# A change to a kernel

A Trainium2 kernel in raw Bass. Each change is traced through the code before it is run; then its result is given, and at the end why.

## The inputs

From the reference program:

~~~python
D_MODEL = 1024
BATCH = 1
SEQ = 256
DEPTH = 2
CONV_DIM = 512
CONV_WIDTH = 3
RET_HEADS = 4
RET_HEAD_DIM = 128
RET_DIM = RET_HEADS * RET_HEAD_DIM
GLA_HEADS = 4
GLA_KEY_HEAD_DIM = 64
GLA_VAL_HEAD_DIM = 128
GLA_KEY_DIM = GLA_HEADS * GLA_KEY_HEAD_DIM
GLA_VAL_DIM = GLA_HEADS * GLA_VAL_HEAD_DIM
GLA_GATE_RANK = 16
GLA_GATE_TAU = 16.0
N_BRANCHES = 3
CHUNK = 64
D_FF = (((8 * D_MODEL + 2) // 3 + 255) // 256) * 256
ROPE_BASE = 10000.0
EPS = 1e-6
IN_COLS = 3 * CONV_DIM + 4 * RET_DIM + 2 * GLA_KEY_DIM + 2 * GLA_VAL_DIM + GLA_GATE_RANK + N_BRANCHES * D_MODEL
GRID_W = 64
CTX_LEN = 256
CONV_K = 31
MLSTM_HEADS = 4
MLSTM_DIM = 1024
MLSTM_HEAD_DIM = MLSTM_DIM // MLSTM_HEADS
MLSTM_CHUNK = 64
M_INIT = -1e30
ATTN_HEADS = 8
ATTN_KV_HEADS = 2
ATTN_GROUP = ATTN_HEADS // ATTN_KV_HEADS
ATTN_HEAD_DIM = 64
ATTN_DIM = ATTN_HEADS * ATTN_HEAD_DIM
KV_DIM = ATTN_KV_HEADS * ATTN_HEAD_DIM
Q_BLOCK = 128
ROPE_THETA = 10000.0
D_FF_2 = 2816
FFN_CONV_K = 3
N_BRANCH = 3
def setup_inputs(seed=0):
    out = dict(first_inputs(seed))
    for name, value in second_inputs(seed + 1).items():
        if name != "x":
            out[name + "_2"] = value
    return out
def setup_inputs(seed=0):
    import zlib
    import numpy as np
    out = dict(_drawn_inputs(seed))
    spreads = {}
    factors = {'ada_b_2': 4.141,
     'norm1_w_2': 8.0,
     'norm2_w_2': 8.0,
     'branch_gate_b_2': 8.0,
     'conv_dw_b_2': 8.0,
     'conv_ln_w_2': 8.0,
     'conv_ln_b_2': 8.0,
     'mlstm_norm_w_2': 8.0,
     'q_norm_w_2': 8.0,
     'k_norm_w_2': 8.0,
     'ffn_conv_b_2': 8.0}
    for name, (base, spread) in spreads.items():
        noise = np.random.default_rng([zlib.crc32(name.encode()), seed]).standard_normal(out[name].shape)
        drawn = base * np.exp(spread * noise) if base else spread * noise
        out[name] = jnp.asarray(drawn.astype(out[name].dtype))
    for name, factor in factors.items():
        out[name] = (out[name] * factor).astype(out[name].dtype)
    return out
~~~

## The kernel

This version passes the check below. Parts that the changes do not touch are left out, as marked.

~~~python
import numpy as np
import concourse.bass as bass
from concourse import mybir
from concourse.alu_op_type import AluOpType as ALU
F32 = mybir.dt.float32
F32R = mybir.dt.float32r
I32 = mybir.dt.int32
ACT = mybir.ActivationFunctionType
AX_X = mybir.AxisListType.X
P = 128
D = 1024
KD = D // P
SEQ = 256
T2 = 2 * SEQ
X_PIECES = 4
CTX, LAT = (0, SEQ), (SEQ, T2)
DEPTH = 2
EPS = 1e-6
CONV = 512
RH, RD = 4, 128
GH, GK, GV = 4, 64, 128
GTAU = 16.0
RANK = 16
FF = 2816
NFF = FF // P
FF_HALF = NFF // 2
CONV_K = 31
PAD = CONV_K // 2
MH, MD = 4, 256
AH, AKV, AD = 8, 2, 64
AG = AH // AKV
GRID_W = 64
M_INIT = -1e30
GLA_LEVELS = [64, 32, 16, 8, 4, 2, 1]
N_LEV = len(GLA_LEVELS) + 2
UNIT = 8
RAW, SPLIT = 3, 4
MODS = 6
ADA_LAYER = MODS * KD
ADA_UNITS = DEPTH * ADA_LAYER
ADA_SLOTS = 6
ADA_COLS = D // 4
GATES = list(range(3 * KD))
POST1, MID1, PRE1 = 3 * KD, 3 * KD + 1, 3 * KD + 2
FFNS = list(range(3 * KD + 3, 3 * KD + 3 + NFF))
POST2, MID2, PRE2 = FFNS[-1] + 1, FFNS[-1] + 2, FFNS[-1] + 3
N_PLACES = PRE2 + 1
def spread(n, places):
    out = [0] * N_PLACES
    for i in range(n):
        out[places[i * len(places) // n]] += 1
    return out
def ada_places(l):
    counts = spread(18, GATES[2:])
    for place, n in ((POST1, 2), (MID1, 2), (PRE1, 2)):
        counts[place] += n
    for place, n in enumerate(spread(20 if l < DEPTH - 1 else 24, FFNS[:NFF - 4])):
        counts[place] += n
    if l < DEPTH - 1:
        counts[POST2] += 2
        counts[MID2] += 2
    assert sum(counts) == ADA_LAYER
    at, n = [], l * ADA_LAYER
    for more in counts:
        at.append(list(range(n, n + more)))
        n += more
    return at
ADA_AT = [ada_places(_l) for _l in range(DEPTH)]
ROWS_AT, TURN_AT, MOD_AT = {}, {}, {}
for _l in range(DEPTH):
    _free = 0
    for _place, _units in enumerate(ADA_AT[_l]):
        for _u in _units:
            if _u % KD == KD - 1 and _place < POST2:
                _next = [p for p in GATES + FFNS if p > _place and p >= _free]
                ROWS_AT[_l, _next[0]] = TURN_AT[_l, _next[1]] = MOD_AT[_l, _next[2]] = _u // KD
                _free = _next[2]
class Tile:
    def __init__(self, name, array, layer, rows, cols):
        self.name, self.array, self.layer, self.rows, self.cols = name, array, layer, rows, cols
        self.k = len(rows)
        self.wide = len(cols) // P
def span(start, n=P):
    return list(range(start, start + n))
def stream_tiles():
    full = list(range(KD))
    out = []
    def put(name, array, layer, cols, rows=None):
        out.append(Tile(name, array, layer, full if rows is None else rows, cols))
    cu, cb, cc, rq, rk, rv, rg, gq, gk, gv, gr, ga, gates = np.cumsum(
        [0, CONV, CONV, CONV, 512, 512, 512, 512, 256, 256, 512, 512, RANK]).tolist()
    for l in range(DEPTH):
        for i in range(2):
            put("gq", "w_in", l, span(gq + i * P))
            put("gk", "w_in", l, span(gk + i * P))
        put("ga", "w_in", l, span(ga, RANK) + [-1] * (P - RANK))
        for h in range(RH):
            put("rq", "w_in", l, span(rq + h * P))
            put("rk", "w_in", l, span(rk + h * P))
        for v in range(2):
            put("rv", "w_in", l, span(rv + 256 * v, 256))
        for v in range(2):
            put("gv", "w_in", l, span(gv + 256 * v, 256))
        for i in range(4):
            put("cu", "w_in", l, span(cu + i * P))
            put("cc", "w_in", l, span(cc + i * P))
# ... lines 107 to 109 left out
        for i in range(4):
            put("gr", "w_in", l, span(gr + i * P))
        for b, name in enumerate(("w_branch_a", "w_branch_b", "w_branch_c")):
            for f in range(KD):
                put("gate", "w_in", l, span(gates + b * D + f * P))
                put("branch", name, l, span(f * P), list(range(4)))
        for f in range(KD):
            put("out", "w_out", l, span(f * P))
        for t in range(NFF):
            put("ffg", "w_ffn_gate", l, span(t * P))
            put("ffu", "w_ffn_up", l, span(t * P))
        for f in range(KD):
            put("ffd", "w_ffn_down", l, span(f * P), list(range(NFF)))
    cu, mq, mk, mv, mo, mg, aq, ak, av, bg = np.cumsum([0, 2 * CONV, D, D, D, D, 16, 512, 128, 128]).tolist()
    pair = [span(j * AD, AD) + span((j + AG) * AD, AD) for j in range(AG)]
# ... lines 125 to 162 left out
def att_steps(l):
    return [(q, j, g, T2 if q >= 2 else SEQ) for q in range(0 if l < DEPTH - 1 else 2, 4)
            for j in range(AG) for g in range(AKV)]
def att_before(l):
    return sum(len(att_steps(i)) for i in range(l))
EARLY = 3
TAPS1 = [0, 6, 11, 16, 21, 26, CONV_K]
def mixer2(l):
    out = [("c", 0), ("c", 1), ("glu", 0), ("c", 2), ("c", 3), ("taps", (0, 0, CONV_K)), ("glu", 2),
           ("q", 0), ("q", 1), ("q", 2), ("q", 3), ("k", 0)]
    fill = [[("v", 0)], [("mg", 0)], [("vturn", 0), ("gturn", 0), ("gate", (0, 0))], [("mq", 0), ("glsg", 0)],
            [("mk", 0)], [("mv", 0)], [("gate", (0, f)) for f in range(1, EARLY)]]
    out.append(("qsq", 0))
    for j in range(AG + 3):
        if j <= AG:
            out.append(("qsum", j))
        if j < AG:
            out.append(("qsq", j + 1))
        if j >= 2:
            out.append(("qrot", j - 2))
        out += fill[j]
        if 1 <= j <= AG + 1:
            out.append(("qscale", j - 1))
        if j:
            out.append(("taps", (2, TAPS1[j - 1], TAPS1[j])))
    out.append(("gsum", 0))
    n = len(att_steps(l)) + 2
    ln_at = {0: 0, 1: 1, 4: 2, 6: 3}
    conv = []
    for f in range(KD + 1):
        if f < KD:
            conv += [("gate", (0, f))] if f >= EARLY + 2 else []
            conv.append(("branch", (0, f)))
        if f:
            conv.append(("merge", (0, f - 1)))
    placed = 0
    for i in range(n):
        out.append(("att", i))
        if i in ln_at:
            out.append(("ln", ln_at[i]))
            out += [("gate", (0, EARLY + ln_at[i]))] if ln_at[i] < 2 else []
        if i > 6:
# ... lines 205 to 207 left out
    def merges(*fs):
        return [(s, (1, f)) for f in fs for s in ("gate", "branch", "merge")]
    out += [("rows", 0)] + merges(0)
    for h in range(MH):
        out += [("mscore", h), ("mmax", (h, 0)), ("em", (h, 0)), ("warg", (h, 0, 0)), ("warg", (h, 0, 1)),
                ("wmul", (h, 0, 0)), ("warg", (h, 0, 2)), ("wmul", (h, 0, 1)), ("wmul", (h, 0, 2))]
        out.append(("mo", h))
        out += [("mv", h)] if h else []
        out += [("acc", (h, 0, 0)), ("warg", (h, 0, 3)), ("acc", (h, 0, 1)), ("wmul", (h, 0, 3)),
# ... lines 217 to 222 left out
        out += [("mq", h + 1)] if h + 1 < MH else [("gate", (2, 1))]
        out.append(("hsq", h))
        out += [("mk", h + 1)] if h + 1 < MH else []
        out.append(("hout", h))
    for f in range(KD):
        out += [("gate", (2, f + 1))] if 1 <= f < KD - 1 else []
        out += [("branch", (2, f)), ("merge", (2, f))]
    return out
TILES = stream_tiles()
N_BLOCKS = sum(t.k * t.wide for t in TILES)
N_UNITS = N_BLOCKS // UNIT
# ... lines 234 to 238 left out
    def put(block):
        nonlocal n
        blocks[n // UNIT, :, n % UNIT, :block.shape[1]] = block
        n += 1
# ... lines 243 to 259 left out
def vector_layout():
    at, out = 0, {}
    def put(name, n):
        nonlocal at
        out[name] = (at, n)
        at += n
# ... lines 266 to 273 left out
    for l in range(DEPTH):
# ... lines 275 to 284 left out
        put(("k_norm_w_2", l), 1)
        put(("ffn_conv_w_2", l), 3 * 2 * NFF)
        put(("ffn_conv_b_2", l), 2 * NFF)
        put(("ada_b_2", l), 6 * KD)
    put("c", 2 * KD)
    return out, at
VEC, N_VEC = vector_layout()
def pack_vectors(inputs):
    vec = np.zeros((P, N_VEC), np.float32)
    def columns(a):
        return np.ascontiguousarray(a.reshape(-1, P).T)
# ... lines 296 to 311 left out
CONST_PARTS = [("ones", P), ("ident", P), ("rot_ret", P), ("rot_att", P), ("upto", P), ("from", P),
               ("one64", P), ("cos_ax", SEQ), ("sin_ax", SEQ), ("head_row", MH * P), ("inv_freq", 1)]
CONST = {}
for _name, _n in CONST_PARTS:
    CONST[_name] = (sum(n for _, n in CONST_PARTS[:len(CONST)]), _n)
N_CONST = sum(n for _, n in CONST_PARTS)
N_DECAY = RH * 3 * P
def constants():
    c = np.zeros((P, N_CONST), np.float32)
    def at(name):
        return c[:, CONST[name][0]:CONST[name][0] + CONST[name][1]]
    p, n = np.arange(P)[:, None], np.arange(P)[None, :]
    at("ident")[:] = p == n
    def rotation(half):
        r = np.zeros((P, P), np.float32)
        for base in range(0, P, 2 * half):
            for i in range(half):
                r[base + half + i, base + i] = -1.0
                r[base + i, base + half + i] = 1.0
        return r
# ... lines 332 to 342 left out
    at("cos_ax")[:] = np.tile(np.cos(ang).T, (4, 1))
    at("sin_ax")[:] = np.tile(np.sin(ang).T, (4, 1))
# ... lines 345 to 347 left out
    at("inv_freq")[:, 0] = np.tile((10000.0 ** (-np.arange(half, dtype=np.float32) / half)).astype(np.float32), 2)
    decay = np.zeros((P, RH, 3, P), np.float32)
    for h in range(RH):
        log_g = np.log(1.0 - 2.0 ** (-5.0 - h))
        for b, off in enumerate((0, P, 0)):
            diff = n + off - p
            decay[:, h, b, :] = np.where(diff >= 0, np.exp(log_g * np.maximum(diff, 0)), 0.0)
    masks = np.zeros((P, len(GLA_LEVELS) + 1, P), np.int32)
    for i, m in enumerate(GLA_LEVELS):
        masks[:, i, :] = (p // (2 * m) == n // (2 * m)) & (p % (2 * m) < m) & (n % (2 * m) >= m)
    masks[:, -1, :] = p == n
    return c, decay.reshape(P, N_DECAY), masks.reshape(P, -1)
class Expect:
    def __init__(self, engine):
        self.engine, self.seen = engine, {}
    def need(self, sem, more=1):
        self.seen[sem.name] = self.seen.get(sem.name, 0) + more
        self.engine.wait_ge(sem, self.seen[sem.name])
    def later(self, sem, more):
        self.seen[sem.name] = self.seen.get(sem.name, 0) + more
        return self.seen[sem.name]
class Chain:
    def __init__(self, engine, sem):
        self.engine, self.sem, self.n = engine, sem, 0
    def do(self, instruction):
        instruction.then_inc(self.sem, 1)
        self.n += 1
        return self.n
    def settle(self, n=None):
        self.engine.wait_ge(self.sem, self.n if n is None else n)
FEW, MANY = [0, 1], [0, 1, 3, 4, 5, 6, 7]
class Place:
    def __init__(self):
        self.first_out, self.first_block, self.outs = [], [], []
        self.bank, self.before, last_out = [], [], {}
        out = block = 0
        for t in TILES:
            self.first_out.append(out)
            self.first_block.append(block)
            n = 1
            if t.wide == 2:
                n = 2 if t.array == "w_in" else T2 // P
            self.outs.append(n)
            pool = MANY if t.name in ("fa", "fg", "fd") or t.array == "w_out_2" else FEW
            for i in range(out, out + n):
                at = pool[(pool.index(self.bank[-1]) + 1) % len(pool)] if i and self.bank[-1] in pool else pool[0]
                self.bank.append(at)
                self.before.append(last_out.get(at, 0))
                last_out[at] = i + 1
            out += n
            block += t.k * t.wide
        self.free, ends = [None] * N_UNITS, 0
        for i, t in enumerate(TILES):
            b0, b1 = self.first_block[i], self.first_block[i] + t.k * t.wide
            for u in range(b0 // UNIT, (b1 - 1) // UNIT + 1):
# ... lines 403 to 409 left out
PLACE = Place()
FFN2_AT = [next(i for i, t in enumerate(TILES) if t.name == "fa" and t.layer == l) for l in range(DEPTH)]
def load_order():
    tile_of = {}
    for i, t in enumerate(TILES):
        if t.array == "w_in" or t.array in ("w_branch_a", "w_branch_b", "w_branch_c", "w_out") or t.name in ("ffu", "ffd"):
            tile_of.setdefault((t.layer, t.name), []).append(i)
    def unit_after(i):
        return (PLACE.first_block[i] + TILES[i].k * TILES[i].wide - 1) // UNIT - 1
    order = [(n - RAW - SPLIT, 0, n) for n in range(N_UNITS)]
    for l in range(DEPTH):
        def at(place):
            if place in GATES:
                return unit_after(tile_of[l, "branch"][place])
            if place < FFNS[0]:
                return unit_after(tile_of[l, "out"][KD - 1])
            if place in FFNS:
                return unit_after(tile_of[l, "ffu"][place - FFNS[0]])
            return unit_after(tile_of[l, "ffd"][KD - 1])
# ... lines 429 to 433 left out
LOADS = load_order()
def mixer_stack_kernel(nc, stream, vectors, consts, decay, gla_masks, positions, x_in, ctx_in, out):
    names = set()
    class Region:
        def __init__(self, start, size):
            self.at, self.end = start, start + size
        def put(self, name, shape, dtype=F32):
            size = 4 * int(np.prod(shape[1:]))
            size += -size % 32
            assert self.at + size <= self.end, (name, self.at + size - self.end)
            assert name not in names
            names.add(name)
            t = nc.alloc_sbuf_tensor_at(name, shape, dtype, offset=self.at)
            self.at += size
            return t
        def view(self):
            return Region(self.at, self.end - self.at)
        def part(self, size):
            self.at += size
            assert self.at <= self.end
            return Region(self.at - size, size)
# ... lines 455 to 473 left out
    RY = sbuf.part(8 * NFF * SEQ)
    RE = sbuf.view()
# ... lines 476 to 574 left out
    def c_(name):
        return cst[:, CONST[name][0]:CONST[name][0] + CONST[name][1]]
    def v_(name, l, i=0, n=1):
        return vec[:, VEC[name, l][0] + i:VEC[name, l][0] + i + n]
    ident, ones = c_("ident"), c_("ones")
    def query_squares(j):
        return pt_sb[:, 0, :] if j % 2 else a_sq[:, :]
    def query_roots(j):
        return p_sb[:, 0, :] if j % 2 else sd[:, :]
    def gate_rows(b, f):
        return wgt[:, f, :] if b == 0 and f < EARLY else gate_sb[:, f % 2, :]
    banks = [nc.alloc_psum_tensor(f"bank{i}", [P, T2], F32) for i in range(8)]
    STAT, X = banks[2], banks[3:8]
    def sem(name):
        return nc.alloc_semaphore(name)
# ... lines 590 to 598 left out
    tile_done = sem("tile_done")
    tile_out = sem("tile_out")
# ... lines 601 to 659 left out
    def spans(direction, tile, c0):
        own = tile * P
        if direction == 0:
            lo = max(own, c0)
            return [(lo, T2)], own if own >= c0 else None
        if tile < 2:
            if c0:
                return [(SEQ, T2)], None
            return ([(0, T2)] if tile == 1 else [(0, P), (SEQ, T2)]), own
        return [(SEQ, own + P)], own
    ORDER = {0: [0, 1, 2, 3], 1: [1, 0, 3, 2]}
    def hull(ranges):
        return ranges[0][0], ranges[-1][1]
    with nc.Block() as block:
# ... lines 674 to 681 left out
            def load(unit):
                if unit >= RAW:
                    sp.wait_ge(lo_ready, unit - RAW + 1)
                sp.dma_start(raw[:, unit % RAW, :], stream[ADA_UNITS + unit]).then_inc(raw_loaded[unit % RAW], 16)
            def load_modulation(unit):
                l, i, slot = unit // ADA_LAYER, unit % ADA_LAYER, unit % ADA_SLOTS
                if i >= ADA_SLOTS:
                    sp.wait_ge(ada_used, unit - ADA_SLOTS + 1)
                else:
                    sp.wait_ge(y_rows, 2 * RH * l + (RH if slot < ADA_SLOTS - 1 else 2 * RH))
                    sp.wait_ge(gla_o_out, GH * (l + 1))
                sp.dma_start(ada_raw[slot], stream[unit].rearrange("p (a n) -> p a n", n=SEQ))\
                    .then_inc(ada_loaded[slot], 16)
# ... lines 695 to 711 left out
        def _(pool):
            step = RAW * SPLIT
            def low_part(unit, ordinal):
                pool.wait_ge(hi_ready, ordinal)
                nc.gpsimd.tensor_tensor(w_lo[:, unit % SPLIT, :], raw[:, unit % RAW, :], w_hi[:, unit % SPLIT, :],
                                        ALU.subtract).then_inc(lo_ready, 1)
            with pool.Fori(0, N_UNITS // step) as i:
                for j in range(step):
                    low_part(j, i * step + (j + 1))
            for unit in range(N_UNITS // step * step, N_UNITS):
                low_part(unit, unit + 1)
        @block.tensor
        def _(pe):
            E = Expect(pe)
            at = {"tile": 0, "unit": -1, "stat": 0, "rows": 0}
            def wait_unit(u):
                if u > at["unit"]:
                    pe.wait_ge(lo_ready, u + 1)
                    at["unit"] = u
            def bank_of(n):
                if PLACE.before[n]:
                    pe.wait_ge(tile_out, PLACE.before[n])
                return banks[PLACE.bank[n]]
            def product(x_hi, x_lo, c0, c1, count=1, fresh=None, late=None, more=1):
                for i_tile in range(count):
                    t, n, b = TILES[at["tile"]], PLACE.first_out[at["tile"]], PLACE.first_block[at["tile"]]
                    acc = bank_of(n)[:, c0:c1]
                    for k in range(t.k):
# ... lines 740 to 749 left out
                        if k == t.k - 1:
                            last.then_inc(tile_done, 1)
                        elif i == UNIT - 1:
                            last.then_inc(unit_used, 1)
                    at["tile"] += 1
            def values(first, count=1):
                for _ in range(count):
                    t, n, b = TILES[at["tile"]], PLACE.first_out[at["tile"]], PLACE.first_block[at["tile"]]
                    for i in range(PLACE.outs[at["tile"]]):
                        acc = bank_of(n + i)[:, 0:2 * P]
                        c = first + i * P
                        for k in range(t.k):
# ... lines 762 to 766 left out
                            last = nc.tensor.matmul(acc, h_lo[:, k, c:c + P], wh, start=False, stop=k == t.k - 1)
                        last.then_inc(tile_done, 1)
                    at["tile"] += 1
            def row_sum(i, n, row, c0, c1, weights=ones):
                E.need(sq_ready)
                if i == 0:
                    if at["stat"]:
                        E.need(std_ready)
                    at["stat"] += 1
                last = nc.tensor.matmul(STAT[:, c0:c1], weights, row, start=i == 0, stop=i == n - 1)
                if i == n - 1:
                    last.then_inc(stat_ready, 1)
            def last_rows_sum(c0, c1):
                row_sum(0, 2, work[:, 0, c0:c1], c0, c1)
                E.need(sq_tile, KD)
                nc.tensor.matmul(STAT[:, c0:c1], ones, work[:, KD - 1, c0:c1], start=False, stop=True)\
                    .then_inc(stat_ready, 1)
            def norm_sum(k, c0, c1):
                row_sum(k, KD, work[:, k, c0:c1], c0, c1)
            def norm_sums(c0, c1):
                for k in range(KD):
                    norm_sum(k, c0, c1)
            def projected(x_hi, x_lo, c0, c1, cols, fresh, more=1):
                product(x_hi, x_lo, c0, c1, KD, fresh=fresh, more=more)
                last_rows_sum(*cols)
            def modulation_unit(unit):
                part, k, slot = unit // KD, unit % KD, unit % ADA_SLOTS
                acc = X[1 + part % 3]
                pe.wait_ge(ada_loaded[slot], 16 * (unit // ADA_SLOTS + 1))
                if unit == 0:
                    pe.wait_ge(silu_c_ready, 1)
                if k == 0 and part >= 3:
                    pe.wait_ge(ada_rows_out, part - 2)
                for j in range(4):
                    last = nc.tensor.matmul(acc[32 * j:32 * j + 2, 0:ADA_COLS], silu_c[:, k, :], ada_raw[slot][:, j, :],
                                            start=k == 0, stop=k == KD - 1)
                last.then_inc(ada_used, 1)
            def turn_modulation(part):
                pe.wait_ge(ada_rows_out, part + 1)
                pe.wait_ge(gla_o_out, GH * (part // MODS + 1))
                if part:
                    pe.wait_ge(mod_ready, part)
                for j in range(2):
                    last = nc.tensor.transpose(X[4][:, j * P:(j + 1) * P], ada_rows[:, j * P:(j + 1) * P], ident)
                last.then_inc(ada_turned, 1)
            def modulation_at(l, place):
                for unit in ADA_AT[l][place]:
                    modulation_unit(unit)
                if (l, place) in TURN_AT:
                    turn_modulation(TURN_AT[l, place])
            pe.wait_ge(ones_loaded, 16)
            c0, c1 = LAT
            for l in range(DEPTH):
                norm_sums(c0, c1)
                if l:
                    modulation_at(l - 1, PRE2)
                pe.wait_ge(cst_loaded, 16)
                outs = {}
# ... lines 825 to 911 left out
                product(y1_hi, y1_lo, 0, SEQ, KD, fresh=merged_ready)
                modulation_at(l, POST1)
                last_rows_sum(c0, c1)
                modulation_at(l, MID1)
                norm_sums(c0, c1)
                modulation_at(l, PRE1)
                for t in range(NFF):
                    product(h_hi, h_lo, c0, c1, 2, fresh=None if t else h_ready)
                    modulation_at(l, FFNS[t])
                product(hid_hi, hid_lo, 0, SEQ, KD, fresh=ff_ready)
                modulation_at(l, POST2)
                last_rows_sum(c0, c1)
                modulation_at(l, MID2)
            for l in range(DEPTH):
                c0 = 0 if l < DEPTH - 1 else SEQ
# ... lines 927 to 931 left out
                for step, i in mixer2(l):
# ... lines 933 to 969 left out
                    elif step == "gsum":
                        E.need(lsg_ready)
                        for t in range(4):
                            for d in range(2):
# ... lines 974 to 977 left out
                                else:
                                    parts = [(j, "ones") for j in (0, 1, *range(t + 1, 4))] + [(t, "from")]
                                for n, (j, name) in enumerate(parts):
                                    last = nc.tensor.matmul(X[4][:, (2 * t + d) * MH:(2 * t + d + 1) * MH], c_(name),
                                                            lsg[:, j, 8 * d + MH:8 * d + 2 * MH], start=n == 0,
# ... lines 983 to 1088 left out
        def _(act):
            E = Expect(act)
            C = Chain(act, act_chain)
            at = {"tile": 0, "unit": 0}
            def split_through(u):
                while at["unit"] <= min(u, N_UNITS - 1):
                    n = at["unit"]
                    act.wait_ge(raw_loaded[n % RAW], 16 * (n // RAW + 1))
                    if n >= SPLIT:
                        kind, count = PLACE.free[n - SPLIT]
                        act.wait_ge(tile_done if kind == "tile" else unit_used, count)
                    nc.scalar.activation(w_hi[:, n % SPLIT, :], raw[:, n % RAW, :], ACT.Copy).then_inc(hi_ready, 1)
                    at["unit"] += 1
            def next_tile():
                i = at["tile"]
                first, t = PLACE.first_block[i], TILES[i]
                last = (first + t.k * t.wide - 1) // UNIT
                split_through(first // UNIT + SPLIT - 1 if t.wide == 2 else last + SPLIT - 1)
                at["tile"] += 1
                return PLACE.first_out[i]
            def take(dst, c0, c1, func=ACT.Copy, scale=1.0, bias=0.0):
                n = next_tile()
                E.need(tile_done)
                src = banks[PLACE.bank[n]][:dst.shape[0], c0:c1]
                if len(dst.shape) == 3:
                    src = src.rearrange("p (s n) -> p s n", n=SEQ)
                nc.scalar.activation(dst, src, func, bias=bias, scale=scale).then_inc(tile_out, 1)
            def take_values(dst, v):
                n = next_tile()
                for i in range(PLACE.outs[at["tile"] - 1]):
                    E.need(tile_done)
                    nc.scalar.activation(dst[:, i, v * 2 * P:(v + 1) * 2 * P], banks[PLACE.bank[n + i]][:, 0:2 * P],
                                         ACT.Copy).then_inc(tile_out, 1)
            def square(k, src, c0, c1, done):
                nc.scalar.activation(work[:, k, c0:c1], src[:, k, c0:c1], ACT.Square).then_inc(done, 1)
            def squares_of_x(c0, c1, updated=True):
                for k in range(KD):
                    if updated:
                        E.need(x_ready)
                    else:
                        act.wait_ge(x_loaded[k * X_PIECES // KD], 16)
                    square(k, xs, c0, c1, sq_ready)
            def root(c0, c1, n, dst=sd):
                nc.scalar.preload_act_table(ACT.Sqrt)
                E.need(stat_ready)
                nc.scalar.activation(dst[:, c0:c1], STAT[:, c0:c1], ACT.Sqrt, bias=eps[:, 0:1], scale=1.0 / n)\
                    .then_inc(std_ready, 1)
            def split_norm(c0, c1):
                for k in range(KD):
                    E.need(norm_rows)
                    nc.scalar.activation(h_hi[:, k, c0:c1], work[:, k, c0:c1], ACT.Copy).then_inc(hi_done, 1)
            def split_shifted(n, l, c0):
                for k in range(KD):
                    E.need(norm_rows)
                    for i in range(c0 // SEQ, 2):
                        part = slice(i * SEQ, (i + 1) * SEQ)
                        last = nc.scalar.activation(h_hi[:, k, part], work[:, k, part], ACT.Identity,
                                                    bias=mod[:, l, 3 * n * KD + k, i:i + 1])
                    last.then_inc(hi_done, 1)
            def take_rows(x0, x1):
                c0, c1 = LAT
                for f in range(KD):
                    n = next_tile()
                    E.need(tile_done)
                    src = banks[PLACE.bank[n]][:, x0:x1]
                    nc.scalar.activation(work[:, f, c0:c1], src, ACT.Square).then_inc(sq_tile, 1)
                    nc.scalar.activation(mix[:, f, c0:c1], src, ACT.Copy).then_inc(tile_out, 1)
            def square_update(c0, c1, next_norm):
                for f in range(KD + 1):
                    if next_norm and f:
                        act.wait_ge(tile_out, n + 1)
                        square(f - 1, xs, c0, c1, sq_tile)
                    if f < KD:
                        n = next_tile()
                        E.later(tile_done, 1)
            E.need(eps_ready)
            c0, c1 = LAT
            for l in range(DEPTH):
                squares_of_x(c0, c1, updated=l > 0)
                root(c0, c1, D)
                split_through(0)
                split_norm(c0, c1)
                def split_y(b, rows):
                    E.need(y_rows)
                    nc.scalar.activation(y1_hi[:, b, :], rows, ACT.Copy).then_inc(y_hi_done, 1)
                def square_heads(o, i):
                    nc.scalar.activation(o_sq[:, i, :], o[:, 2 * i:2 * i + 2, :], ACT.Square).then_inc(sq_ready, 1)
                for step, i in MIX1:
                    if step == "g":
                        for j in range(2):
                            take(gqk[:, 0, j, :], c0, c1, scale=GK ** -0.5)
                            take(gqk[:, 1, j, :], c0, c1)
                        take(ga_t[:, :], c0, c1)
                    elif step == "r":
                        take(rq_raw[:, i, 0, :], c0, c1, scale=RD ** -0.5)
                        take(rq_raw[:, i, 1, :], c0, c1)
                    elif step == "rv":
                        take_values(rv, i)
                    elif step == "gv":
                        take_values(gv, i)
                    elif step == "c":
                        if i >= 2:
                            act.wait_ge(conv_used, 4 * l + i - 1)
                        for j in range(3):
                            take(conv_in[:, i % 2, j, :], c0, c1)
                    elif step == "rg":
                        for j in range(RH):
                            take(silu_r[:, j, :], c0, c1, ACT.Silu)
                    elif step == "gr":
                        for j in range(GH):
                            take(silu_g[:, j, :], c0, c1, ACT.Silu)
                    elif step == "logit":
                        act.wait_ge(vec_loaded, 16)
                        E.need(logit_done)
                        for j in range(2):
                            last = nc.scalar.activation(logit[:, j, :], X[0][:, j * SEQ:(j + 1) * SEQ], ACT.Identity,
                                                        bias=v_("gla_b_a", l, j))
                        last.then_inc(logit_out, 1)
                        act.wait_ge(logit_out, l + 1)
                        C.do(nc.scalar.activation(gdec[:, :, :], logit[:, :, :], ACT.Abs))
                        C.settle()
# ... lines 1210 to 1239 left out
                def merged(f):
                    E.need(merged_rows)
                    nc.scalar.activation(y1_hi[:, f, :], mix[:, f, c0:c1], ACT.Copy).then_inc(merged_hi, 1)
                for b in range(3):
                    for f in range(KD):
                        if b or f >= 2:
                            act.wait_ge(merge_used, 3 * KD * l + KD * b + f - 1)
                        take(gate1[:, f % 2, :], c0, c1, ACT.Tanh, scale=0.5)
                        take(branch1[:, f % 2, :], 0, SEQ, scale=0.5)
# ... lines 1249 to 1266 left out
                split_norm(c0, c1)
                for t in range(NFF):
                    take(ff_g[:, t % 2, :], c0, c1, ACT.Silu)
                    take(ff_u[:, t % 2, :], c0, c1)
# ... lines 1271 to 1273 left out
                E.need(ff_rows)
                nc.scalar.activation(hid_hi[:, NFF - 1, :], ff_p[:, (NFF - 1) % 2, :], ACT.Copy).then_inc(ff_hi, 1)
                take_rows(0, SEQ)
                root(c0, c1, D)
            act.wait_ge(mod_ready, MODS * DEPTH)
            act.wait_ge(ctx_loaded, 16)
            act.wait_ge(half_ready, 1)
            for l in range(DEPTH):
                c0 = 0 if l < DEPTH - 1 else SEQ
# ... lines 1283 to 1289 left out
                for step, i in mixer2(l):
                    if step == "c":
                        if i >= 2:
                            act.wait_ge(cin_used, 4 * l + i - 1)
                        take(cin[:, i % 2, 0, cols], c0, T2, scale=0.5)
                        take(cin[:, i % 2, 1, cols], c0, T2, ACT.Tanh, scale=0.5)
# ... lines 1296 to 1314 left out
                    elif step == "gate":
                        b, f = i
                        n = KD * (3 * l + b) + f
                        if b or f >= EARLY + 2:
                            act.wait_ge(merge2_used, n - 1)
                        i_bias = (0, 2, 1)[b] * KD + f
                        take(gate_rows(b, f)[:, cols], c0, T2, ACT.Tanh, scale=0.5, bias=half_b[:, l, i_bias:i_bias + 1])
                    elif step == "branch":
                        b, f = i
                        n = KD * (3 * l + b) + f
                        if n >= 2:
                            act.wait_ge(merge2_used, n - 1)
                        take(branch_sb[:, f % 2, cols], c0, T2, scale=0.5)
                    elif step == "qsq":
                        a = c0 if i < AG else 0
                        act.wait_ge(tile_out, outs["q", i] if i < AG else outs["k", 0])
                        nc.scalar.activation(query_squares(i)[:, a:T2], aq[:, i, a:T2], ACT.Square).then_inc(sq_ready, 1)
                    elif step == "qsum":
                        if i >= 2:
                            act.wait_ge(aq_scaled, (AG + 1) * l + i - 1)
                        root(c0 if i < AG else 0, T2, AD, query_roots(i))
                    elif step == "vturn":
# ... lines 1337 to 1346 left out
                    elif step == "att":
# ... lines 1348 to 1353 left out
                        if 1 <= i <= len(steps):
                            keys, b = steps[i - 1][3], (i - 1) % 2
                            E.need(a_turned)
                            if i > 2:
                                act.wait_ge(a_o_done, before + i - 2)
                            nc.scalar.activation(pt_sb[:, b, 0:keys], X[2 + b][:, 0:keys], ACT.Copy).then_inc(a_pt, 1)
                        if i >= 2 and steps[i - 2][2] == 1:
                            q, j, _, _ = steps[i - 2]
                            act.wait_ge(a_o_done, before + i - 1)
                            nc.scalar.activation(y2_hi[:, 4 + j, q * P:(q + 1) * P], X[4][:, 0:P], ACT.Copy)\
                                .then_inc(a_o_hi, 1)
# ... lines 1365 to 1369 left out
                    elif (step, i) == ("ln", 1):
                        act.wait_ge(aq_scaled, (AG + 1) * (l + 1))
                        root(c0, T2, CONV)
                    elif (step, i) == ("ln", 2):
# ... lines 1374 to 1385 left out
                    elif step == "em":
                        h, d = i
                        E.need(em_in)
                        if d:
                            act.wait_ge(m_taken, 2 * (l * MH + h) + 1)
                        nc.scalar.activation(em[:, cols], X[4][:, cols], ACT.Exp, scale=-1.0).then_inc(em_out, 1)
                    elif step == "warg":
# ... lines 1393 to 1402 left out
                    elif step == "hout":
                        for j in range(2):
                            E.need(y_rows)
                            nc.scalar.activation(y2_hi[:, 2 * i + j, cols], hacc[:, j, cols], ACT.Copy)\
                                .then_inc(y_hi_done, 1)
                    outs[step, i] = E.seen.get(tile_done.name, 0)
                act.wait_ge(tile_done, outs["gate", (2, KD - 1)])
                for f in range(KD):
                    E.need(merged_rows)
# ... lines 1412 to 1415 left out
                for half in range(2):
                    n0 = NFF * l + FF_HALF * half
                    gate_bank = []
                    for t in range(FF_HALF + 2):
                        if t < FF_HALF:
                            if t >= 2:
                                act.wait_ge(ff2_rows, n0 + t - 1)
                            for j in range(2):
                                n, i = next_tile(), j * NFF + half * FF_HALF + t
                                E.need(tile_done)
                                nc.scalar.activation(fc[:, t % 2, j, cols], banks[PLACE.bank[n]][:, c0:T2], ACT.Identity,
                                                     bias=v_("ffn_conv_b_2", l, i),
                                                     scale=v_("ffn_conv_w_2", l, 2 * NFF + i)).then_inc(fc_mid, 1)
                            gate_bank.append(banks[PLACE.bank[n]])
                        if 1 <= t <= FF_HALF:
                            E.need(fc_rows)
# ... lines 1432 to 1439 left out
        def _(dve):
            E = Expect(dve)
            C = Chain(dve, dve_chain)
            V = nc.vector
            MUL, ADD, SUB = ALU.mult, ALU.add, ALU.subtract
            def inverse_root(c0, c1, roots=sd):
                E.need(std_ready)
                C.do(V.reciprocal(roots[:, c0:c1], roots[:, c0:c1]))
                C.settle()
            def norm1(name, l):
                c0, c1 = LAT
                inverse_root(c0, c1)
                for k in range(KD + 2):
                    if k < KD:
                        V.scalar_tensor_tensor(work[:, k, c0:c1], xs[:, k, c0:c1], v_(name, l, k), sd[:, c0:c1],
                                               MUL, MUL).then_inc(norm_rows, 1)
                    if k >= 2:
                        E.need(hi_done)
                        V.tensor_tensor(h_lo[:, k - 2, c0:c1], work[:, k - 2, c0:c1], h_hi[:, k - 2, c0:c1], SUB)\
                            .then_inc(h_ready, 1)
            def add_square(k, c0, c1):
                E.need(sq_tile)
                if k > 1:
                    C.settle(added[0])
                if k:
                    last = V.tensor_tensor(work[:, 0, c0:c1], work[:, 0, c0:c1], work[:, k, c0:c1], ADD)
                    if k < KD - 2:
                        added[0] = C.do(last)
                    else:
                        last.then_inc(sq_ready, 1)
            added = {}
            def add_normed(name, l):
                c0, c1 = LAT
                E.later(tile_out, KD)
                for k in range(KD - 1):
                    add_square(k, c0, c1)
                E.later(sq_tile, 1)
                inverse_root(c0, c1)
                dve.wait_ge(tile_out, E.seen[tile_out.name])
                written = []
                for k in range(KD + 1):
                    if k < KD:
                        written.append(C.do(V.scalar_tensor_tensor(work[:, k, c0:c1], mix[:, k, c0:c1], v_(name, l, k),
                                                                   sd[:, c0:c1], MUL, MUL)))
                    if k:
# ... lines 1485 to 1488 left out
            def rotation_angles():
# ... lines 1490 to 1493 left out
                ROUND = 1.5 * 2.0 ** 23
                TURN = (6.28125, 0.0019350051879882812)
# ... lines 1496 to 1513 left out
            def take_modulation(part):
                dve.wait_ge(ada_used, KD * (part + 1))
                V.tensor_copy(ada_rows, X[1 + part % 3][:, 0:ADA_COLS]).then_inc(ada_rows_out, 1)
            def add_modulation(part):
                l, i = part // MODS, part % MODS * KD
                dve.wait_ge(ada_turned, part + 1)
                turned = X[4][:, 0:2 * P].rearrange("p (c j r) -> p j c r", c=2, j=4)[:, :, :, 0:2]
                bias = v_("ada_b_2", l, i, KD).rearrange("p (j c) -> p j c", c=2).unsqueeze(3).to_broadcast([P, 4, 2, 2])
                V.tensor_tensor(mod[:, l, i:i + KD, :].rearrange("p (j c) s -> p j c s", c=2), turned, bias, ADD)\
                    .then_inc(mod_ready, 1)
            def modulation_at(l, place):
                if (l, place) in MOD_AT:
                    add_modulation(MOD_AT[l, place])
                if (l, place) in ROWS_AT:
                    take_modulation(ROWS_AT[l, place])
            for i in range(X_PIECES):
                dve.wait_ge(x_loaded[i], 16)
            dve.wait_ge(vec_loaded, 16)
            c0, c1 = LAT
            for l in range(DEPTH):
# ... lines 1534 to 1538 left out
                def pairs(level):
                    return gmask[:, level, :].unsqueeze(1).unsqueeze(1).to_broadcast([P, 2, 2, P])
                def blocks_of(bank):
                    return bank[:, :].rearrange("p (h j n) -> p h j n", h=2, j=2)
                def head_norm(o, i, name):
                    inverse_root(0, T2)
                    for h in (2 * i, 2 * i + 1):
                        C.do(V.scalar_tensor_tensor(o[:, h, :], o[:, h, :], v_(name, l, h),
                                                    sd[:, h % 2 * SEQ:(h % 2 + 1) * SEQ], MUL, MUL))
                    C.settle()
                    for h in (2 * i, 2 * i + 1):
                        gate = (silu_r if o is o_ret else silu_g)[:, h, :]
                        V.tensor_tensor(o[:, h, :], o[:, h, :], gate, MUL).then_inc(y_rows, 1)
                def head_low(o, i, first):
                    for h in (2 * i, 2 * i + 1):
                        E.need(y_hi_done)
                        last = V.tensor_tensor(y1_lo[:, first + h, :], o[:, h, :], y1_hi[:, first + h, :], SUB)
                    if i:
                        last.then_inc(y_ready, 1)
# ... lines 1558 to 1662 left out
                def merged_low(f):
                    E.need(merged_hi)
                    V.tensor_tensor(y1_lo[:, f, :], mix[:, f, SEQ:T2], y1_hi[:, f, :], SUB).then_inc(merged_ready, 1)
# ... lines 1666 to 1694 left out
                for t in range(NFF):
                    E.need(tile_out, 2)
                    if t >= 2:
                        dve.wait_ge(ff_ready, NFF * l + t - 1)
                    V.tensor_tensor(ff_p[:, t % 2, :], ff_g[:, t % 2, :], ff_u[:, t % 2, :], MUL).then_inc(ff_rows, 1)
                    if t:
                        dve.wait_ge(ff_hi, NFF * l + t)
                        V.tensor_tensor(hid_lo[:, t - 1, :], ff_p[:, (t - 1) % 2, :], hid_hi[:, t - 1, :], SUB)\
                            .then_inc(ff_ready, 1)
                    modulation_at(l, FFNS[t])
                dve.wait_ge(ff_hi, NFF * (l + 1))
                V.tensor_tensor(hid_lo[:, NFF - 1, :], ff_p[:, (NFF - 1) % 2, :], hid_hi[:, NFF - 1, :], SUB)\
                    .then_inc(ff_ready, 1)
# ... lines 1708 to 1725 left out
            def add_gated(part_of_mod, l, c0, first_tile, next_norm):
                for f in range(KD):
                    n = PLACE.first_out[first_tile + f]
                    E.later(tile_out, 1)
                    dve.wait_ge(tile_done, n + 1)
                    for i in range(c0 // SEQ, 2):
                        part = slice(i * SEQ, (i + 1) * SEQ)
# ... lines 1733 to 1751 left out
            for l in range(DEPTH):
# ... lines 1753 to 1764 left out
                def by_stream(rows):
                    return rows.rearrange("p (s n) -> p s n", n=SEQ)
                steps, before = att_steps(l), att_before(l)
                outs = {}
                COUNT = {"c": 2, "q": 1, "k": 1, "v": 1, "mg": 1, "mq": 2, "mk": 2, "mv": 4, "mo": 2, "gate": 1, "branch": 1}
# ... lines 1770 to 2000 left out
def kernel(**inputs):
# ... lines 2002 to 2005 left out
    def rows(a):
        return np.ascontiguousarray(a.T.reshape(KD, P, SEQ).transpose(1, 0, 2))
# ... lines 2008 to 2018 left out
    args = [nc.dram_tensor(n, a.shape, mybir.dt.from_np(a.dtype), kind="ExternalInput").ap()
            for n, a in arrays.items()]
    out = nc.dram_tensor("out_rows", (P, KD, SEQ), F32, kind="ExternalOutput").ap()
# ... lines 2022 to 2025 left out
~~~

## The check

Each version is built for the chip and then run in the instruction-level simulator with its race detector on. The run must end, and the outputs must be finite and agree with the reference within bounds. A version can fail by a data race, a semaphore race, a deadlock, NaN or inf, wrong values, a read of memory that it has not written, or a refusal by the build. The simulator fills memory that was never written with NaN and refuses most reads of bytes that still belong to an earlier tile. The race detector takes semaphore waits and drains, with what follows from them, as order. Queue order serves between TensorE's matmuls and transposes, except in the row-tile case below; on another engine it does not order a compute instruction's write after an earlier compute instruction's read, whatever the distance. It also counts as data races, when nothing orders them, two engines on one PSUM bank and 32-partition quadrant, reads included; two matmuls from different row tiles of one tiling mode into one bank and quadrant; and two Pool instructions in which different Q7 cores both read or both write the same 16 partitions, the cores being counted from each operand's start partition. A wait on an engine's compute instruction covers its earlier compute instructions. Most reads of SBUF or PSUM bytes last written under another tensor's name are refused, padding included.

## Change 1, to the kernel above

~~~diff
--- before.py
+++ after.py
@@ -51,14 +51,15 @@
         out[places[i * len(places) // n]] += 1
     return out
 def ada_places(l):
-    counts = spread(18, GATES[2:])
-    for place, n in ((POST1, 2), (MID1, 2), (PRE1, 2)):
+    counts = spread(14 if l < DEPTH - 1 else 17, GATES[2:])
+    for place, n in ((POST1, 2), (MID1, 4), (PRE1, 5)):
         counts[place] += n
-    for place, n in enumerate(spread(20 if l < DEPTH - 1 else 24, FFNS[:NFF - 4])):
+    for place, n in enumerate(spread(13 if l < DEPTH - 1 else 20, FFNS[:NFF - 4])):
         counts[place] += n
     if l < DEPTH - 1:
         counts[POST2] += 2
-        counts[MID2] += 2
+        counts[MID2] += 4
+        counts[PRE2] += 4
     assert sum(counts) == ADA_LAYER
     at, n = [], l * ADA_LAYER
     for more in counts:
@@ -1154,13 +1155,14 @@
                     nc.scalar.activation(work[:, f, c0:c1], src, ACT.Square).then_inc(sq_tile, 1)
                     nc.scalar.activation(mix[:, f, c0:c1], src, ACT.Copy).then_inc(tile_out, 1)
             def square_update(c0, c1, next_norm):
+                outs = []
                 for f in range(KD + 1):
+                    if f < KD:
+                        outs.append(next_tile())
+                        E.later(tile_done, 1)
                     if next_norm and f:
-                        act.wait_ge(tile_out, n + 1)
+                        act.wait_ge(tile_out, outs[f - 1] + 1)
                         square(f - 1, xs, c0, c1, sq_tile)
-                    if f < KD:
-                        n = next_tile()
-                        E.later(tile_done, 1)
             E.need(eps_ready)
             c0, c1 = LAT
             for l in range(DEPTH):
~~~

### Trace

**1. The hunks.**
- Hunk 1, `ada_places`: new counts. It moves modulation units between places, so it changes `ADA_AT`, and through it `ROWS_AT`, `TURN_AT`, `MOD_AT` and `LOADS`. It touches slots `ada_raw[0..5]`, banks X[1..3] and X[4], and semaphores `ada_loaded`, `ada_used`, `ada_rows_out`, `ada_turned` and `mod_ready`.
- Hunk 2, `square_update`: `next_tile()` and `E.later` now come before the wait on `tile_out` and the square of f-1. It touches `raw`, `w_hi`, `hi_ready` and `sq_tile`.

**2. Do the sums hold?** For l=0: 14+2+4+5 = 25, +13 = 38, +2+4+4 = 48. For l=1: 17+11 = 28, +20 = 48. `ADA_LAYER` is 6*8 = 48, so `assert sum(counts) == ADA_LAYER` holds for both.

**3. Place numbers.** GATES are 0..23, POST1=24, MID1=25, PRE1=26, FFNS=27..48, POST2=49, MID2=50, PRE2=51. `counts[PRE2]` is index 51 of 52, which is legal.

**4. `square_update`.** At f=0 the list gets tile 0 only. At f=1 it gets tile 1, then ACT waits for `outs[0] + 1` and squares tile 0. At f=8 no tile is taken and `outs[7]` exists. The waited count is the same as before for each f. Could the earlier `next_tile` stall? It calls `split_through(last+3)`, whose last split waits for `PLACE.free[last-1]`, a release by TensorE. For an 8-block tile aligned to a unit that is tile f-1, and the square of f-1 needed that tile anyway. For an 11-block `fd` tile the release can lie inside tile f. TensorE then needs a bank from the seven of `MANY`, so at most the output of tile f-7, which does not need the square of f-1 as far as the printed lines show. `add_gated` is partly left out. No cycle is visible here.

**5. Slots with 11 units between POST1 and PRE1.** `load_modulation` waits `ada_used >= unit-5`. Unit 24 (last of PRE1) waits for 19, which TensorE gives in MID1. ACT needs weights only through `last+3` for the last `out` tile, and a weight key of `n - 7` puts those ahead of a key of last-1. TensorE can therefore reach MID1 and PRE1. How the modulation keys are formed is in left-out lines of `load_order`; nothing printed closes a cycle.

**6. PRE2 units.** Units 44..47 now run in layer 1, through `if l: modulation_at(l - 1, PRE2)`, after `norm_sums`. They read slots 2..5. Could the layer 1 mixer overwrite those slots first? The printed takes (`gqk`, `rq_raw`, `rv`) wait on `tile_done` of products issued after these matmuls. The Trainium skill states that matmuls complete in program order, so such a wait covers them. Unit 47 waits for `ada_used >= 42`, met in MID2.

**7. The maps for l=0, by hand.** The 14 gate units land on places 2,3,5,6,8,9,11,13,14,16,17,19,20,22.
- Unit 7 is on 13: rows 14, turn 15, mod 16.
- Unit 15 is on POST1=24: rows 27, turn 28, mod 29.
- Unit 23 is on PRE1 (20..24): first free place 29, so 29, 30, 31.
- FFN units 25..37 land on 27,28,29,31,32,33,35,36,38,39,40,42,43. Unit 31 is the seventh, on 35: rows 36, turn 37, mod 38.
- Unit 39 is on POST2=49 (units 38, 39).
- Unit 47 is on PRE2=51.

**8. Does unit 39 get an entry?** The condition is `_u % KD == KD - 1 and _place < POST2`. For unit 39, 49 < 49 is false, so part 4 gets no entry in `ROWS_AT`, `TURN_AT` or `MOD_AT`. In the old version 18+6+20 = 44 units came before POST2. Unit 39 was FFN index 15, 15*18//20 = 13, place 40, with rows 41, turn 42, mod 43. Only part 5 (unit 47, on MID2) was outside the maps, so left-out code had exactly one part to finish, and no hunk adds another.

**9. What follows if nobody takes part 4?** The printed `modulation_at` calls do parts 0..3 in layer 0, so `ada_rows_out` stands at 4. Handling part 5 makes it 5. `turn_modulation(5)` has `pe.wait_ge(ada_rows_out, 6)`, and also `pe.wait_ge(mod_ready, 5)` with only 4 given. Neither is met. `add_modulation(5)` on DVE waits `ada_turned >= 6`, also unmet. TensorE and DVE stand, and ACT's later `act.wait_ge(mod_ready, MODS * DEPTH)` would need 12.

**10. Could left-out code cover part 4?** The lines that finish part 5 are left out. A loop over every part missing from the maps would cover it, but it would need take, turn, add, then the same again, since `ada_rows` holds one part and `take_modulation` has no wait on `ada_turned`. The old schedule never required that. This remains the uncertainty.

**11. Maps for l=1.** Local unit 7 is on 11 (rows 12, 13, 14). Unit 15 is on 21 (rows 22, turn 23, mod 27). Unit 23 is on PRE1 (rows 27, 28, 29). At place 27 DVE runs `add_modulation` before `take_modulation`, so `ada_rows` is already turned. The 20 FFN units end by index 17, so three later places exist. All six parts are mapped.

**12. Bank reuse.** Part 3 starts at unit 24 in PRE1 and needs `ada_rows_out >= 1`, given at place 14. Part 5 starts at unit 40 in MID2 and needs 3, given at 29. Part 6 needs 4, given at 36. These hold without part 4. The break is in the turns, whose waits count every part.

**13. Weighing.** `square_update` and the slot loads show no fault. The strongest finding is that unit 39 falls on POST2 and drops out of all three maps, while every turn counts all earlier parts. Unless unseen code handles more than the one part it had to, TensorE waits for a count that never comes, on every schedule. The forecast is a deadlock around the turn of part 5 at the start of layer 1.

Verdict before the run: it deadlocks (chance of passing: 20 in 100).

### Result

The version deadlocked.

~~~text
DeadlockException: Deadlock detected!
simulate(): machine quiescent with 9 timeline(s) still parked — deadlock:
  Core 0: PE waits for DVE, DVE waits for PE.
  The program has branches, so an instruction said to be still to come may never run.
  Core 0: PE is stuck at I-6272 (EventSemaphore, just before kernel.py:811): ada_rows_out (Sem110) is 5 and must be >= 6. DVE I-26468 (TensorCopy, kernel.py:1518) would add 1, but comes 176 instructions after I-26178, where DVE is stuck; 5 more instructions would add to it.
  Core 0: DVE is stuck at I-26178 (TensorTensor, kernel.py:1524): ada_turned (Sem111) is 4 and must be >= 6. PE I-6274 (Matmult, kernel.py:811) would add 1, but comes 2 instructions after I-6272, where PE is stuck; 6 more instructions would add to it.
  Core 0: SP is stuck at I-575 (DMACopy, kernel.py:686): lo_ready (Sem114) is 160 and must be >= 161. PL I-1627 (TensorTensor, kernel.py:717) adds 1 on each pass of its loop, and PL is stuck in that loop at I-1643; 11 more instructions would add to it.
  Core 0: PL is stuck at I-1643 (TensorTensor, kernel.py:717): hi_ready (Sem113) is 160 and must be >= 161. ACT I-21775 (Activation, kernel.py:1101) would add 1, but comes 2 instructions after I-21772, where ACT is stuck; 463 more instructions would add to it.
  Core 0: ACT is stuck at I-21772 (Activation, k
~~~

## Trying a fix

Steps 8 and 9 found it: unit 39 sits on POST2, so part 4 is unmapped. PE's `ada_rows_out` is 5, needing 6; DVE's `ada_turned` is 4, needing 6. Forty units must precede POST2. Moving its two units into the FFN spread keeps the MID2 and PRE2 counts.

~~~diff
--- before.py
+++ after.py
@@ -55,8 +55,7 @@
     for place, n in ((POST1, 2), (MID1, 4), (PRE1, 5)):
         counts[place] += n
-    for place, n in enumerate(spread(13 if l < DEPTH - 1 else 20, FFNS[:NFF - 4])):
+    for place, n in enumerate(spread(15 if l < DEPTH - 1 else 20, FFNS[:NFF - 4])):
         counts[place] += n
     if l < DEPTH - 1:
-        counts[POST2] += 2
         counts[MID2] += 4
         counts[PRE2] += 4
~~~

The layer 0 sum is 25 + 15 + 4 + 4 = 48. Unit 31 falls on place 34, with its maps at 35, 36 and 37; unit 39 falls on 43, with 44, 45 and 46. Part 4 is thus finished before part 5. The remaining risk is that the deadlock hid a race in layer 1 over the slots or bank that the PRE2 units use, or a blocked load in the left-out order. Chance of passing: 80 in 100.

The patched version passed the check.

The run confirms that a version with unit 39 on place 43 completes; the patched version was not run on a chip. It cures the fault: part 4 gets rows, turn and mod places again, and the waits are untouched. It gives up the two units on POST2 and puts two more into the FFN spread. Hunk 2 passed together with these counts, so it is not proven alone. The code that finishes part 5 is left out, so the patch relies on it as it stands, for one part only.

## Why change 1 failed

The rule that decides the case is in the code: the waits of `turn_modulation` and `add_modulation` count every earlier part, so each part but the one finished outside the maps must end on a place before POST2. Before the change the counts alone gave this; no printed assertion checks it. On a chip the same waits could not be met; the Trainium skill's page on debugging hangs lists unsatisfiable semaphore waits as a cause (not run).

The trace in hindsight. Step 8 decided it with "49 < 49 is false", and step 9 drew from it unmet waits that include the two in the message. The places that step 7 gives units 7, 15, 23 and 31 hold on a recount. Step 10's doubt rested on left-out lines; the result settles it, since `ada_rows_out` at 5 shows that one part beyond the four was taken. That take needs `ada_used` at 48, hence unit 47 on PRE2, which agrees with the start of layer 1 in step 13. Step 4 leaned partly on left-out lines; its `square_update` order also stands in the patched version.

To carry over. When a change moves work between places of a schedule, recompute which place the last unit of each part falls on, and check that every part still passes the filter that schedules its follow-up or is finished by other code, above all where later waits count all earlier parts.
